# A change to a kernel

A Trainium2 kernel in Tile for eight cores. Each change is traced through the code before it is run; then its result is given, and at the end why.

## The inputs

From the reference program:

~~~python
D_MODEL = 1024
BATCH = 1
SEQ = 1024
DEPTH = 1
N_HEADS_A = 16
N_KV_A = 2
HEAD_DIM_A = 64
GROUP_A = N_HEADS_A // N_KV_A
CMP_BLOCK = 32
CMP_STRIDE = 16
CMP_HIDDEN = 128
SEL_BLOCK = 64
SEL_TOPK = 16
WINDOW = 512
Q_BLOCK = 128
N_HEADS_R = 4
KEY_DIM_R = 128
VAL_DIM_R = 256
RET_CHUNK = 128
D_FF = ((8 * D_MODEL + 767) // 768) * 256
ROPE_THETA = 10000.0
EPS = 1e-6
NEG = -1e30
BIG = 1e9
W_Q_A = N_HEADS_A * HEAD_DIM_A
W_KV_A = 3 * 2 * N_KV_A * HEAD_DIM_A
W_G_A = 3 * N_HEADS_A
W_Q_R = N_HEADS_R * KEY_DIM_R
W_K_R = N_HEADS_R * KEY_DIM_R
W_V_R = N_HEADS_R * VAL_DIM_R
W_G_R = N_HEADS_R * VAL_DIM_R
W_MERGE = 2 * D_MODEL
IN_WIDTHS = (W_Q_A, W_KV_A, W_G_A, W_Q_R, W_K_R, W_V_R, W_G_R, W_MERGE)
IN_SPLITS = tuple(int(v) for v in np.cumsum(IN_WIDTHS)[:-1])
N_IN = sum(IN_WIDTHS)
kernel_name = "nsa_retention_gated_hybrid_block"
_drawn_inputs = setup_float32
def setup_float32(seed: int = 0) -> dict:
    key = jax.random.key(0)
    ks = jax.random.split(key, 20)
    f32 = jnp.float32
    L = DEPTH
    nrm = lambda k, shape, s: jax.random.normal(k, shape, f32) * s
    gain = lambda k: 1.0 + 0.1 * jax.random.normal(k, (L, D_MODEL), f32)
    cmp_in = CMP_BLOCK * HEAD_DIM_A
    return {
        "x": jax.random.normal(ks[0], (BATCH, SEQ, D_MODEL), f32),
        "g_pre_mix": gain(ks[1]),
        "w_in": nrm(ks[2], (L, D_MODEL, N_IN), D_MODEL ** -0.5),
        "cmp_pos_k": nrm(ks[3], (L, CMP_BLOCK, HEAD_DIM_A), 0.1),
        "cmp_w1_k": nrm(ks[4], (L, cmp_in, CMP_HIDDEN), cmp_in ** -0.5),
        "cmp_w2_k": nrm(ks[5], (L, CMP_HIDDEN, HEAD_DIM_A), CMP_HIDDEN ** -0.5),
        "cmp_pos_v": nrm(ks[6], (L, CMP_BLOCK, HEAD_DIM_A), 0.1),
        "cmp_w1_v": nrm(ks[7], (L, cmp_in, CMP_HIDDEN), cmp_in ** -0.5),
        "cmp_w2_v": nrm(ks[8], (L, CMP_HIDDEN, HEAD_DIM_A), CMP_HIDDEN ** -0.5),
        "w_branch_a": nrm(ks[9], (L, N_HEADS_A * HEAD_DIM_A, D_MODEL), (N_HEADS_A * HEAD_DIM_A) ** -0.5),
        "w_branch_b": nrm(ks[10], (L, N_HEADS_R * VAL_DIM_R, D_MODEL), (N_HEADS_R * VAL_DIM_R) ** -0.5),
        "w_out": nrm(ks[11], (L, D_MODEL, D_MODEL), D_MODEL ** -0.5),
        "g_post_mix": gain(ks[12]),
        "g_pre_ffn": gain(ks[13]),
        "w_ffn_gate": nrm(ks[14], (L, D_MODEL, D_FF), D_MODEL ** -0.5),
        "w_ffn_up": nrm(ks[15], (L, D_MODEL, D_FF), D_MODEL ** -0.5),
        "w_ffn_down": nrm(ks[16], (L, D_FF, D_MODEL), D_FF ** -0.5),
        "g_post_ffn": gain(ks[17]),
    }
def setup_float32(seed=0):
    import zlib
    import numpy as np
    out = dict(_drawn_inputs(seed))
    spreads = {}
    factors = {'cmp_pos_k': 8.0}
    for name, (base, spread) in spreads.items():
        noise = np.random.default_rng([zlib.crc32(name.encode()), seed]).standard_normal(out[name].shape)
        drawn = base * np.exp(spread * noise) if base else spread * noise
        out[name] = __import__('jax').numpy.asarray(drawn.astype(out[name].dtype))
    for name, factor in factors.items():
        out[name] = (out[name] * factor).astype(out[name].dtype)
    return out
def setup_inputs():
    return {k: jnp.asarray(v).astype(jnp.bfloat16) for k, v in setup_float32(0).items()}
~~~

## The kernel

This version passes the check below. Lines that stand in the diff are not repeated here, as marked.

~~~python
from contextlib import ExitStack
import numpy as np
import ml_dtypes
import concourse.bass as bass
import concourse.tile as tile
from concourse import mybir
from concourse.kernels.custom_comms.mesh import (
    tile_mesh_allgather_device,
    tile_mesh_alltoall_device,
)
BF = mybir.dt.bfloat16
F32 = mybir.dt.float32
ACT = mybir.ActivationFunctionType
ALU = mybir.AluOpType
AX = mybir.AxisListType
GROUPS = [list(range(8))]
NPBF = ml_dtypes.bfloat16
S = 1024
D = 1024
P = 128
KT = 8
NT = 8
DFF = 2816
FT = DFF // P
EPS = 1e-6
NEG = -1e30
O_KV = 1024
O_GA = O_KV + 768
O_QR = O_GA + 48
O_KR = O_QR + 512
O_VR = O_KR + 512
O_GR = O_VR + 1024
O_M = O_GR + 1024
def input_shard_spec():
    return {}
def _tables():
    pos = np.arange(S, dtype=np.float64)
    def rope(d):
        half = d // 2
        inv = (10000.0 ** (-np.arange(half, dtype=np.float64) * 2.0 / d))
        ang = (pos[None, :] * inv[:, None])
        c, s = np.cos(ang), np.sin(ang)
        return np.concatenate([c, c], 0), np.concatenate([s, s], 0)
    c64, s64 = rope(64)
    c128, s128 = rope(128)
    cs = np.stack([
        np.concatenate([c64, c64], 0),
        np.concatenate([s64, s64], 0),
        c128, s128], 1)
    def rot_t(d):
        half = d // 2
        r = np.zeros((d, d))
        for i in range(half):
            r[i, i + half] = -1.0
            r[i + half, i] = 1.0
        return r.T
    r64 = np.zeros((P, P))
    r64[:64, :64] = rot_t(64)
    r64[64:, 64:] = rot_t(64)
    kk = np.arange(P)[:, None]
    qq = np.arange(P)[None, :]
    m_diag_q = np.where(qq.T.reshape(-1, 1) >= kk.reshape(1, -1), 0.0, NEG)
    m_edge_k = np.where(kk > qq, 0.0, NEG)
    m_edge_q = m_edge_k.T
    mats = np.concatenate([
        np.eye(P), r64, rot_t(128),
        m_diag_q, m_edge_q], 1)
    n = np.arange(64)
    t = np.arange(S)
    valid = (n[None, :] * 16 + 31 <= t[:, None]) & (n[None, :] < 63)
    mc = np.where(valid, 0.0, NEG)
    mcq = mc.reshape(NT, P, 64).transpose(1, 0, 2).reshape(P, NT * 64)
    mck = np.full((P, NT, P), NEG)
    mck[:64] = mc.T.reshape(64, NT, P)
    mck = mck.reshape(P, NT * P)
    i = np.arange(P, dtype=np.float64)
    rt = np.zeros((8, P, 2 * P + 2), np.float32)
    sc = 128.0 ** -0.5
    for c in range(8):
        h = c // 2
        lg = np.log1p(-(2.0 ** (-5.0 - h)))
        diff = i[:, None] - i[None, :]
        dec = np.where(diff >= 0, np.exp(lg * np.maximum(diff, 0)), 0.0)
        rt[c, :, 0:P] = dec.T * sc
        rt[c, :, P:2 * P] = (np.exp(lg * (i + 1.0)) * sc)[None, :]
        rt[c, :, 2 * P] = np.exp(lg * (P - 1.0 - i))
        rt[c, :, 2 * P + 1] = np.exp(lg * P)
    return (cs.astype(NPBF), mats.astype(NPBF),
            np.concatenate([mcq, mck], 1).astype(NPBF), rt)
def kernel(tc, ins, outs):
    nc = tc.nc
    cs_np, mats_np, mc_np, rt_np = _tables()
    d_cs = nc.inline_tensor(cs_np, name="t_rope")
    d_mats = nc.inline_tensor(mats_np, name="t_mats")
    d_mc = nc.inline_tensor(mc_np, name="t_cmask")
    d_rt = nc.inline_tensor(rt_np, name="t_ret")
    x = ins["x"][0]
    w_in = ins["w_in"][0].rearrange("(k p) c -> p k c", p=P)
    pid = nc.sync.partition_id()
    grp = nc.sync.snap(pid // 4)
    tg = nc.sync.snap(pid % 4)
    pv = nc.vector.partition_id()
    g4v = nc.vector.snap((pv // 4) * 4)
    pa = nc.scalar.partition_id()
    g4a = nc.scalar.snap((pa // 4) * 4)
    with ExitStack() as es:
# ... lines 107 to 114 stand in the diff
        tc.swap_default_side()
        at = aes.enter_context(tc.sbuf_pool(name="at", bufs=1))
        fr = fes.enter_context(tc.sbuf_pool(name="fr", bufs=1))
        tmp = fes.enter_context(tc.sbuf_pool(name="tmp", bufs=2))
        tc.swap_default_side()
        nhalf = con.tile([P, 1], F32, name="nhalf")
        nc.gpsimd.memset(nhalf[:], -0.5)
        x2 = []
        for t in range(2):
            xt = fr.tile([P, D], BF, name="x2_%d" % t)
            nc.sync.dma_start(out=xt[:], in_=x[bass.ds(tg * 256 + t * P, P), :])
            x2.append(xt)
        mats = con.tile([P, 5 * P], BF, name="mats")
        nc.scalar.dma_start(out=mats[:], in_=d_mats[:, :])
        ident = mats[:, 0:P]
        r64 = mats[:, P:2 * P]
        r128 = mats[:, 2 * P:3 * P]
        mdq = mats[:, 3 * P:4 * P]
        meq = mats[:, 4 * P:5 * P]
# ... lines 134 to 144 stand in the diff
        kvo = [O_KV + j * 128 + grp * 64 for j in range(6)]
        c0 = chunk(wp, [(0, wcol(kvo[0], 64), 64), (64, wcol(kvo[1], 64), 64),
                        (128, wcol(kvo[2], 64), 64), (192, wcol(kvo[4], 64), 64),
                        (768, wcol(kvo[3], 64), 64), (832, wcol(kvo[5], 64), 64),
                        (896, wcol(O_GA + grp * 24, 24), 24),
                        (256, wcol(grp * 512, 512), 512)])
        cs = fr.tile([P, 4, 256], BF, name="cs")
        nc.sync.dma_start(out=cs[:], in_=d_cs[:, :, bass.ds(tg * 256, 256)])
        xown = con.tile([P, D], BF, name="xown")
        c1 = chunk(wp, [(0, wcol(O_QR + grp * 256, 256), 256), (256, wcol(O_KR + grp * 256, 256), 256),
                        (512, wcol(O_VR + grp * 512, 512), 512)])
        nc.sync.dma_start(out=xown[:], in_=x[bass.ds(tg * 256 + grp * P, P), :])
        pn = at.tile([32, 2, 64], BF, name="pn")
        nc.scalar.dma_start(out=pn[:, 0, :], in_=ins["cmp_pos_k"][0])
        nc.scalar.dma_start(out=pn[:, 1, :], in_=ins["cmp_pos_v"][0])
        cw1 = at.tile([P, 32, P], BF, name="cw1")
        nc.sync.dma_start(out=cw1[0:64], in_=ins["cmp_w1_k"][0].rearrange("(l d) h -> d l h", d=64))
        nc.sync.dma_start(out=cw1[64:128], in_=ins["cmp_w1_v"][0].rearrange("(l d) h -> d l h", d=64))
        cw2 = at.tile([P, 2, 64], BF, name="cw2")
        nc.sync.dma_start(out=cw2[:, 0, :], in_=ins["cmp_w2_k"][0])
        nc.sync.dma_start(out=cw2[:, 1, :], in_=ins["cmp_w2_v"][0])
        mcm = at.tile([P, NT * 64 + NT * P], BF, name="mcm")
        nc.sync.dma_start(out=mcm[:], in_=d_mc[:, :])
        mcq = mcm[:, 0:NT * 64]
# ... lines 169 to 176 stand in the diff
        nc.vector.tensor_copy(gpre[:], pg[:])
        def rms_r(src, n_scale, post=1.0, junk=None):
            ss = sm.tile([P, 1], F32, name="ss")
            nc.scalar.activation(out=junk, in_=src, func=ACT.Square, accum_out=ss[:])
            r = sm.tile([P, 1], F32, name="r")
            nc.vector.tensor_scalar(out=r[:], in0=ss[:], scalar1=n_scale * n_scale / D / (post * post), scalar2=EPS / (post * post), op0=ALU.mult, op1=ALU.add)
            r2 = sm.tile([P, 1], F32, name="r2")
            nc.gpsimd.tensor_tensor(out=r2[:], in0=r[:], in1=nhalf[:], op=ALU.pow)
            return r2
        def norm_t(src, dst, gcol, xs, junk=None):
            r = rms_r(src[:], 1.0, junk=(xs[:] if junk is None else junk))
            nc.vector.tensor_scalar_mul(out=xs[:], in0=src[:], scalar1=r[:])
            pt = ps1.tile([P, KT, P], BF, name="pt", tag="mm")
            for k in range(KT):
                nc.tensor.transpose(pt[:, k, :], xs[:, k * P:(k + 1) * P], ident)
            nc.vector.tensor_tensor(out=dst, in0=pt[:], in1=gcol.unsqueeze(2).to_broadcast([P, KT, P]), op=ALU.mult)
        h2 = fr.tile([P, KT, 256], BF, name="h2")
        kvs = fr.tile([P, 768], BF, name="kvs")
# ... lines 195 to 204 stand in the diff
            zb = tmp.tile([P, 2, 256], BF, name="zb")
            nc.scalar.mul(out=zb[:], in_=pz[:], mul=scale)
            pr = ps1.tile([P, 2, 256], F32, name="pr", tag="mm")
            nc.tensor.matmul(pr[:], rot, zb[:], start=True, stop=True)
            t1 = tmp.tile([P, 2, 256], BF, name="t1")
            nc.vector.tensor_mul(t1[:], zb[:], cs[:, 2 * tbl, :].unsqueeze(1).to_broadcast([P, 2, 256]))
            t2 = tmp.tile([P, 2, 256], BF, name="t2")
            nc.vector.tensor_mul(t2[:], pr[:], cs[:, 2 * tbl + 1, :].unsqueeze(1).to_broadcast([P, 2, 256]))
            return zb, t1, t2
        zb, t1, t2 = pair(c0, 0, 0, r64, 1.0)
        nc.vector.tensor_add(kvs[0:64, 0:256], t1[0:64, 0, :], t2[0:64, 0, :])
# ... lines 216 to 258 stand in the diff
        kwh = at.tile([P, S], BF, name="kwh")
        kcm_a = at.tile([67, P], BF, name="kcm_a")
        kcmh = at.tile([P, 64], BF, name="kcmh")
        for b, t in ((0, kcm_a), (1, ks_a), (2, kw_a)):
            nc.gpsimd.memset(t[:, :] if b == 0 else t[64:67, :], 0.0)
            idc = at.tile([P, 1], F32, name="idc%d" % b)
# ... lines 265 to 279 stand in the diff
        nc.vector.tensor_copy(v4(kwh[64:128, :]), kvr[64:128, bass.ds(g4v, 4), 256:512])
        vs_n = at.tile([P, NT, 65], BF, name="vs_n")
        vw_n = at.tile([P, NT, 65], BF, name="vw_n")
        nc.gpsimd.memset(vs_n[:, :, 64:65], 1.0)
        nc.gpsimd.memset(vw_n[:, :, 64:65], 1.0)
        for t in range(2):
            for o, vt in ((0, vs_n), (64, vw_n)):
                nc.scalar.copy(out=vt[:].rearrange("p (a t) d -> p a t d", t=2)[:, :, t, 0:64], in_=kvr[:, bass.ds(g4a, 4), 512 + t * P + o:512 + t * P + o + 64])
        qT = at.tile([P, S], BF, name="qT")
        qa = at.tile([67, 2, S], BF, name="qa")
        nc.vector.tensor_copy(v4(qT[:]), qrv[:, bass.ds(g4v, 4), :])
        nc.vector.tensor_copy(v4(qa[0:64, 0, :]), qrv[0:64, bass.ds(g4v, 4), :])
        nc.vector.tensor_copy(v4(qa[0:64, 1, :]), qrv[64:128, bass.ds(g4v, 4), :])
        vc_n = at.tile([P, 65], BF, name="vc_n")
        nc.gpsimd.memset(vc_n[:], 0.0)
        nc.gpsimd.memset(vc_n[0:64, 64:65], 1.0)
        ph = [ps1.tile([P, 63], F32, name="ph%d" % a, tag="mm") for a in range(2)]
# ... lines 297 to 307 stand in the diff
        nc.vector.tensor_mul(hq[:], hq[:], hx[:])
        hth = at.tile([P, 2, 63], F32, name="hth")
        nc.scalar.activation(out=hth[:], in_=hq[:], func=ACT.Tanh, scale=float(np.sqrt(2.0 / np.pi)))
        hid = at.tile([P, 2, 63], BF, name="hid")
        nc.vector.scalar_tensor_tensor(out=hid[:], in0=hth[:], scalar=1.0, in1=hx[:], op0=ALU.add, op1=ALU.mult)
        pk = ps1.tile([64, 63], F32, name="pk", tag="mm")
        nc.tensor.matmul(pk[:], cw2[:, 0, :], hid[:, 0, :], start=True, stop=True)
        nc.vector.tensor_scalar_mul(out=kcm_a[0:64, 0:63], in0=pk[:], scalar1=0.5)
        nc.vector.tensor_scalar_mul(out=kcmh[64:128, 0:63], in0=pk[:], scalar1=0.5)
        pk2 = ps1.tile([63, 64], F32, name="pk2", tag="mm")
        nc.tensor.matmul(pk2[:], hid[:, 1, :], cw2[:, 1, :], start=True, stop=True)
        nc.vector.tensor_scalar_mul(out=vc_n[0:63, 0:64], in0=pk2[:], scalar1=0.5)
        qr_t = at.tile([P, S], BF, name="qr_t")
        kr_t = at.tile([P, S], BF, name="kr_t")
        nc.scalar.copy(out=v4(qr_t[:]), in_=rrv[:, bass.ds(g4a, 4), 0:256])
        nc.scalar.copy(out=v4(kr_t[:]), in_=rrv[:, bass.ds(g4a, 4), 256:512])
        vr_n = at.tile([P, NT, P], BF, name="vr_n")
# ... lines 325 to 331 stand in the diff
        Rb = at.tile([P, P], BF, name="Rb")
        fes.close()
        wp2 = es.enter_context(tc.sbuf_pool(name="wp2", bufs=2, reuse_waits="tile"))
# ... lines 335 to 348 stand in the diff
                qs = tmp.tile([P, P], BF, name="qs")
                nc.gpsimd.tensor_tensor(out=qs[:], in0=qr_t[:, cl], in1=rt[:, P:2 * P], op=ALU.mult)
# ... lines 351 to 415 stand in the diff
                    nc.tensor.matmul(st[:, u], ka[:, j * P:(j + 1) * P], qa[:, :, qsl], start=True, stop=(mk != 3))
                    if mk == 3:
                        nc.tensor.matmul(st[:, u], ident, mck[:, qsl].unsqueeze(1).to_broadcast([P, 2, P]), start=False, stop=True)
                nc.scalar.activation(out=pt_all[:, g0:g0 + len(gr_)], in_=st[:, 0:len(gr_)], func=ACT.Exp)
                for u, (ka, j, mk) in enumerate(gr_):
                    v = pt_all[:, g0 + u]
                    if mk == 1:
# ... lines 423 to 491 stand in the diff
        gpm = con.tile([P, D], BF, name="gpm")
        nc.scalar.dma_start(out=gpm[:], in_=ins["g_post_mix"][0:1, :].to_broadcast([P, D]))
        gpf = con.tile([P, D], BF, name="gpf")
        nc.scalar.dma_start(out=gpf[:], in_=ins["g_post_ffn"][0:1, :].to_broadcast([P, D]))
        yr = con.tile([P, D], BF, name="yr")
        for h in range(4):
            rv = ret_all[:, 2 * h:2 * h + 2, :].rearrange("p a b -> p (a b)")
            st6 = sm.tile([P, 6], F32, name="st6")
            nc.vector.bn_stats(st6[:], rv)
            mv = sm.tile([P, 2], F32, name="mv")
            nc.vector.bn_aggr(mv[:], st6[:])
            rs = sm.tile([P, 1], F32, name="rs")
            nc.vector.tensor_scalar(out=rs[:], in0=mv[:, 1:2], scalar1=EPS, scalar2=4.0, op0=ALU.add, op1=ALU.mult)
            rs2 = sm.tile([P, 1], F32, name="rs2")
            nc.gpsimd.tensor_tensor(out=rs2[:], in0=rs[:], in1=nhalf[:], op=ALU.pow)
            rn = tmp.tile([P, 256], BF, name="rn")
            nc.vector.tensor_scalar(out=rn[:], in0=rv, scalar1=mv[:, 0:1], scalar2=rs2[:], op0=ALU.subtract, op1=ALU.mult)
            nc.vector.tensor_mul(yr[:, h * 256:(h + 1) * 256], rn[:], sg[:, h * 256:(h + 1) * 256])
        def transposed(src, dst):
            pt = ps1.tile([P, KT, P], BF, name="ptt", tag="mm")
            for k in range(KT):
                nc.tensor.transpose(pt[:, k, :], src[:, k * P:(k + 1) * P], ident)
            nc.scalar.copy(out=dst[:], in_=pt[:])
# ... lines 515 to 537 stand in the diff
            nc.vector.scalar_tensor_tensor(out=t[:], in0=pz[:], scalar=r[:], in1=gb[:], op0=ALU.mult, op1=ALU.mult)
            nc.vector.tensor_add(dst[:], t[:], res[:])
        pmx = ps2.tile([P, 1024], F32, name="pmx", tag="sp")
# ... lines 541 to 546 stand in the diff
        xs1 = con.tile([P, D], BF, name="xs1")
        norm_t(x1, h2T[:], gpre[:, 8:16], xs1)
        fT = con.tile([P, FT, P], BF, name="fT")
# ... lines 550 to 557 stand in the diff
                    for k in range(KT):
                        nc.tensor.matmul(pz[:, u, :], ww[f // 8][:, k, (f % 8) * P:(f % 8 + 1) * P], h2T[:, k, :], start=(k == 0), stop=(k == KT - 1))
            th = tmp.tile([P, 4, P], BF, name="thf")
            nc.scalar.activation(out=th[:, 0:n], in_=pgt[:, 0:n], func=ACT.Tanh, scale=0.5)
            sgf = tmp.tile([P, 4, P], F32, name="sgf")
# ... lines 563 to 568 stand in the diff
                nc.tensor.matmul(pf[:, hf * 512:(hf + 1) * 512], fT[:, k, :], wd[k // 8][:, k % 8, hf * 512:(hf + 1) * 512], start=(k == 0), stop=(k == FT - 1))
        xo = con.tile([P, D], BF, name="xo")
        post(pf, gpf, x1, xo)
        xall = con.tile([P, 8, D], BF, name="xall")
        tile_mesh_allgather_device(tc, xall[:], xo[:], "R p f -> S p R f", replica_groups=GROUPS)
        ov = outs[0][0].rearrange("(t g p) f -> g p t f", g=2, p=P)
        nc.sync.dma_start(out=ov[0], in_=xall[:, 0:4, :])
        nc.scalar.dma_start(out=ov[1], in_=xall[:, 4:8, :])
~~~

## The check

Each version is built for the chip and then run in the instruction-level simulator with its race detector on. The run must end, and the outputs must be finite and agree with the reference within bounds. A version can fail by a data race, a semaphore race, a deadlock, NaN or inf, wrong values, a read of memory that it has not written, or a refusal by the build. The simulator fills memory that was never written with NaN and refuses most reads of bytes that still belong to an earlier tile. Tile gives a tile its slot at its first write; tiles of one tag take their slots in the order in which the code first writes them, while other ready work may be reordered; a deadlock over slots is found when the kernel is built.

## Change 1, to the kernel above

~~~diff
--- before.py
+++ after.py
@@ -107,8 +107,9 @@
         con = es.enter_context(tc.sbuf_pool(name="con", bufs=1))
         wp = es.enter_context(tc.sbuf_pool(name="wp", bufs=5))
         sm = es.enter_context(tc.sbuf_pool(name="sm", bufs=4))
-        ps1 = es.enter_context(tc.psum_pool(name="ps1", bufs=3))
+        ps1 = es.enter_context(tc.psum_pool(name="ps1", bufs=2))
         ps2 = es.enter_context(tc.psum_pool(name="ps2", bufs=2))
+        psf = es.enter_context(tc.psum_pool(name="psf", bufs=1))
         pso = es.enter_context(tc.psum_pool(name="pso", bufs=1))
         aes = ExitStack()
         fes = ExitStack()
@@ -134,11 +135,19 @@
         gn = con.tile([16, P], BF, name="gn")
         nc.scalar.dma_start(out=gn[0:8, :], in_=ins["g_pre_mix"][0].rearrange("(k p) -> k p", p=P))
         nc.scalar.dma_start(out=gn[8:16, :], in_=ins["g_pre_ffn"][0].rearrange("(k p) -> k p", p=P))
-        seq = {"n": 0}
         def chunk(pool, parts):
             t = pool.tile([P, 8, 1024], BF, name="wch")
             for dst, src, n in parts:
                 nc.sync.dma_start(out=t[:, 0:src.shape[1], dst:dst + n], in_=src)
+            return t
+        stream = []
+        def wload(pool, src):
+            t = pool.tile([P, 8, 1024], BF, name="wch")
+            for k in range(src.shape[1]):
+                d = nc.sync.dma_start(out=t[:, k, 0:src.shape[2]], in_=src[:, k, :])
+                if len(stream) >= 3:
+                    tc.add_manual_dep(d.ins, stream[-3].ins.name, mybir.DependencyInfo(mybir.DependencyClass.Sync, mybir.DependencyReason.DATA), reason="short DMA queue")
+                stream.append(d)
             return t
         def wcol(off, n):
             return w_in[:, :, bass.ds(off, n)]
@@ -169,8 +178,6 @@
         mck = mcm[:, NT * 64:]
         rt = con.tile([P, 2 * P + 2], F32, name="rt")
         nc.sync.dma_start(out=rt[:], in_=d_rt[bass.ds(pid, 1), :, :].rearrange("a p f -> (a p) f"))
-        wgr = chunk(wp, [(0, w_in[:, :, O_GR:O_GR + 1024], 1024)])
-        wm = [chunk(wp, [(0, w_in[:, :, O_M + j * 1024:O_M + (j + 1) * 1024], 1024)]) for j in range(2)]
         pg = ps1.tile([P, 16], BF, name="pg", tag="mm")
         nc.tensor.transpose(pg[:], gn[:], ident[0:16, 0:16])
         gpre = con.tile([P, 16], BF, name="gpre")
@@ -195,10 +202,19 @@
         qsnd = fr.tile([P, 8, 256], BF, name="qsnd")
         rsnd = fr.tile([P, 8, 512], BF, name="rsnd")
         vsnd = fr.tile([P, 8, 2, 134], BF, name="vsnd")
+        kvr = fr.tile([P, 8, 768], BF, name="kvr")
+        qrv = fr.tile([P, 8, 256], BF, name="qrv")
+        rrv = fr.tile([P, 8, 512], BF, name="rrv")
+        vrv = fr.tile([P, 8, 268], BF, name="vrv")
+        ces = ExitStack()
+        cc = ces.enter_context(tc.collective(replica_groups=GROUPS, shared_outs=[kvr[:], qrv[:], rrv[:], vrv[:]], sems=4))
+        def a2a(n, out, in_):
+            inc = cc.remote_dma_broadcast_einops(out, in_, remote_sem=cc.sems[n], rearrange="R p S f -> S p R f")
+            cc.wait_inc(cc.sems[n], inc, acquire=[out])
         for t in range(2):
             norm_t(x2[t], h2[:, :, t * P:(t + 1) * P], gpre[:, 0:8], x2[t], rsnd[:, 2 * t:2 * t + 2, :].rearrange("p a b -> p (a b)"))
         def pair(w, col, tbl, rot, scale):
-            pz = ps1.tile([P, 2, 256], F32, name="pz", tag="mm")
+            pz = ps2.tile([P, 2, 256], F32, name="pz", tag="sp")
             for u in range(2):
                 for k in range(KT):
                     nc.tensor.matmul(pz[:, u, :], w[:, k, col + u * P:col + (u + 1) * P], h2[:, k, :], start=(k == 0), stop=(k == KT - 1))
@@ -216,43 +232,46 @@
         nc.scalar.copy(out=kvs[64:128, 0:256], in_=zb[64:128, 0, :])
         nc.vector.tensor_add(kvs[:, 256:512], t1[:, 1, :], t2[:, 1, :])
         for t in range(2):
-            pz = ps1.tile([P, 152], F32, name="pzn", tag="mm")
+            pz = psf.tile([P, 152], F32, name="pzn", tag="fl")
             for k in range(KT):
                 nc.tensor.matmul(pz[:], h2[:, k, t * P:(t + 1) * P], c0[:, k, 768:920], start=(k == 0), stop=(k == KT - 1))
             nc.vector.tensor_copy(kvs[:, 512 + t * P:512 + (t + 1) * P], pz[:, 0:128])
             for gg in range(2):
                 nc.scalar.activation(out=vsnd[:, gg * 4:gg * 4 + 4, t, 128:134], in_=pz[:, 128:152].rearrange("p (s c) -> p s c", s=4), func=ACT.Tanh, scale=0.5)
-        kvr = fr.tile([P, 8, 768], BF, name="kvr")
-        tile_mesh_allgather_device(tc, kvr[:], kvs[:], "R p f -> S p R f", replica_groups=GROUPS)
+        cc.wait_inc(cc.sems[0], cc.remote_dma_broadcast_einops(kvr[:], kvs[:], remote_sem=cc.sems[0], repeat="R p f -> S p R f"), acquire=[kvr[:]])
         for j in range(2):
             zb, t1, t2 = pair(c0, 256 + j * 256, 0, r64, 0.125)
             dst = qsnd[:].rearrange("p (g s) f -> p g s f", g=2)[:, :, 2 * j:2 * j + 2, :]
             nc.vector.tensor_tensor(out=dst, in0=t1[:].unsqueeze(1).to_broadcast([P, 2, 2, 256]), in1=t2[:].unsqueeze(1).to_broadcast([P, 2, 2, 256]), op=ALU.add)
-        qrv = fr.tile([P, 8, 256], BF, name="qrv")
-        tile_mesh_alltoall_device(tc, qrv[:], qsnd[:], replica_groups=GROUPS)
+        a2a(1, qrv[:], qsnd[:])
         for j in range(2):
             zb, t1, t2 = pair(c1, j * 256, 1, r128, 1.0)
             dst = rsnd[:].rearrange("p (g s b) f -> p g s b f", g=2, s=2)
             for b in range(2):
                 nc.vector.tensor_tensor(out=dst[:, :, :, b, j * 256:(j + 1) * 256], in0=t1[:].unsqueeze(1).to_broadcast([P, 2, 2, 256]), in1=t2[:].unsqueeze(1).to_broadcast([P, 2, 2, 256]), op=ALU.add)
         for t in range(2):
-            pz = ps1.tile([P, 512], F32, name="pzv", tag="mm")
+            pz = psf.tile([P, 512], F32, name="pzv", tag="fl")
             for k in range(KT):
                 nc.tensor.matmul(pz[:], h2[:, k, t * P:(t + 1) * P], c1[:, k, 512:1024], start=(k == 0), stop=(k == KT - 1))
             for gg in range(2):
                 nc.scalar.copy(out=vsnd[:, gg * 4:gg * 4 + 4, t, 0:128], in_=pz[:].rearrange("p (s c) -> p s c", s=4))
-        rrv = fr.tile([P, 8, 512], BF, name="rrv")
-        tile_mesh_alltoall_device(tc, rrv[:], rsnd[:], replica_groups=GROUPS)
-        vrv = fr.tile([P, 8, 268], BF, name="vrv")
-        tile_mesh_alltoall_device(tc, vrv[:], vsnd[:].rearrange("p s t f -> p s (t f)"), replica_groups=GROUPS)
+        a2a(2, rrv[:], rsnd[:])
+        a2a(3, vrv[:], vsnd[:].rearrange("p s t f -> p s (t f)"))
+        ces.close()
         hTo = con.tile([P, KT, P], BF, name="hTo")
         norm_t(xown, hTo[:], gpre[:, 0:8], x2[0])
         pp = ps1.tile([P, 32], BF, name="pp", tag="mm")
         nc.tensor.transpose(pp[:], pn[:].rearrange("l a d -> l (a d)"), ident[0:32, 0:32])
         posT = at.tile([P, 32], BF, name="posT")
         nc.vector.tensor_copy(posT[:], pp[:])
-        kcA = at.tile([P, 64, 16], BF, name="kcA")
-        kcB = at.tile([P, 64, 16], BF, name="kcB")
+        kcT = at.tile([P, 64, 16], BF, name="kcT")
+        pbz = ps1.tile([P, 2, 2], F32, name="pbz", tag="mm")
+        for l in range(32):
+            for a in range(2):
+                lo = 64 * a
+                nc.tensor.matmul(pbz[:, a, 0:1], cw1[lo:lo + 64, l, :], posT[lo:lo + 64, l:l + 1], start=(l == 0 and a == 0), stop=(l == 31), skip_group_check=True)
+        hb = at.tile([P, 2], F32, name="hb")
+        nc.vector.tensor_copy(hb[:], pbz[:, :, 0])
         ks_a = at.tile([67, S], BF, name="ks_a")
         kw_a = at.tile([67, S], BF, name="kw_a")
         ksh = at.tile([P, S], BF, name="ksh")
@@ -265,15 +284,9 @@
             nc.vector.tensor_copy(idc[:], ident[:, 64 + b:65 + b])
             nc.vector.tensor_scalar_add(out=t[64:67, :], in0=t[64:67, :], scalar1=idc[64:67, :])
         nc.gpsimd.memset(kcmh[:], 0.0)
-        kvg = kvr[:, bass.ds(g4v, 4), :]
         def v4(t):
             return t.rearrange("p (a b) -> p a b", a=4)
-        for a, t in ((0, kcA), (1, kcB)):
-            for tt in range(4):
-                nc.vector.tensor_tensor(
-                    out=t[:, tt * 16:(tt + 1) * 16, :],
-                    in0=kvr[:, bass.ds(g4v + tt, 1), 0:256].rearrange("p a (n m) -> p (a n) m", m=16),
-                    in1=posT[:, a * 16:a * 16 + 16].unsqueeze(1).to_broadcast([P, 16, 16]), op=ALU.add)
+        nc.vector.tensor_copy(v4(kcT[:].rearrange("p n m -> p (n m)")), kvr[:, bass.ds(g4v, 4), 0:256])
         nc.vector.tensor_copy(v4(ks_a[0:64, :]), kvr[0:64, bass.ds(g4v, 4), 256:512])
         nc.vector.tensor_copy(v4(ksh[64:128, :]), kvr[0:64, bass.ds(g4v, 4), 256:512])
         nc.vector.tensor_copy(v4(kw_a[0:64, :]), kvr[64:128, bass.ds(g4v, 4), 256:512])
@@ -297,11 +310,11 @@
         for l in range(32):
             for a in range(2):
                 lo = 64 * a
-                src = kcA[lo:lo + 64, 0:63, l] if l < 16 else kcB[lo:lo + 64, 1:64, l - 16]
+                src = kcT[lo:lo + 64, 0:63, l] if l < 16 else kcT[lo:lo + 64, 1:64, l - 16]
                 nc.tensor.matmul(ph[a][:], cw1[lo:lo + 64, l, :], src, start=(l == 0), stop=(l == 31))
         hx = at.tile([P, 2, 63], F32, name="hx")
         for a in range(2):
-            nc.scalar.copy(out=hx[:, a, :], in_=ph[a][:])
+            nc.vector.tensor_scalar_add(out=hx[:, a, :], in0=ph[a][:], scalar1=hb[:, a:a + 1])
         hq = at.tile([P, 2, 63], F32, name="hq")
         nc.vector.tensor_mul(hq[:], hx[:], hx[:])
         nc.vector.tensor_scalar(out=hq[:], in0=hq[:], scalar1=0.044715, scalar2=1.0, op0=ALU.mult, op1=ALU.add)
@@ -325,7 +338,7 @@
         thg = at.tile([P, NT, 6], BF, name="thg")
         for t in range(2):
             nc.scalar.copy(out=vr_n[:].rearrange("p (a t) d -> p a t d", t=2)[:, :, t, :], in_=vrv[:, bass.ds(g4a, 4), t * 134:t * 134 + 128])
-            nc.scalar.copy(out=thg[:].rearrange("p (a t) d -> p a t d", t=2)[:, :, t, :], in_=vrv[:, bass.ds(g4a, 4), t * 134 + 128:t * 134 + 134])
+            nc.scalar.activation(out=thg[:].rearrange("p (a t) d -> p a t d", t=2)[:, :, t, :], in_=vrv[:, bass.ds(g4a, 4), t * 134 + 128:t * 134 + 134], func=ACT.Copy, scale=0.5, bias=0.5)
         rsend = con.tile([P, NT, P], BF, name="rsend")
         ysend = con.tile([P, NT, P], BF, name="ysend")
         R = at.tile([P, P], F32, name="R")
@@ -335,14 +348,34 @@
         tc.swap_default_side()
         tmp = aes.enter_context(tc.sbuf_pool(name="atmp", bufs=2, reuse_waits="tile"))
         tc.swap_default_side()
+        def rows(name):
+            return ins[name][0].rearrange("(k p) c -> p k c", p=P)
+        wgr = wload(wp, w_in[:, :, O_GR:O_GR + 1024])
+        wm = [wload(wp, w_in[:, :, O_M + j * 1024:O_M + (j + 1) * 1024]) for j in range(2)]
+        wb = wload(wp2, rows("w_branch_b"))
+        wa = wload(wp2, rows("w_branch_a"))
+        wo = wload(wp, rows("w_out"))
+        gate_d, up_d, down_d = rows("w_ffn_gate"), rows("w_ffn_up"), rows("w_ffn_down")
+        wg, wu, wd = [], [], []
+        def ffn_load(src, lst, pool, c_, n_):
+            lst.append(wload(pool, src[:, :, c_:c_ + n_]))
+        ffn_load(gate_d, wg, wp, 0, 1024)
+        ret_all = con.tile([P, 8, P], BF, name="ret_all")
+        yaT = con.tile([P, 8, P], BF, name="yaT")
+        ces = ExitStack()
+        cc2 = ces.enter_context(tc.collective(replica_groups=GROUPS, shared_outs=[ret_all[:], yaT[:]], sems=2))
+        def a2b(n, out, in_):
+            inc = cc2.remote_dma_broadcast_einops(out, in_, remote_sem=cc2.sems[n], rearrange="R p S f -> S p R f")
+            cc2.wait_inc(cc2.sems[n], inc, acquire=[out])
         def slot(i):
             return 4 * (i % 2) + i // 2
         def retention(i):
             cl = slice(i * P, (i + 1) * P)
-            pi = ps1.tile([P, P], F32, name="pi", tag="mm")
-            nc.tensor.matmul(pi[:], kr_t[:, cl], qr_t[:, cl], start=True, stop=True)
+            ra = ps1.tile([P, 4, P], F32, name="ra", tag="mm")
+            pi, pu, pkt = ra[:, 0, :], ra[:, 1, :], ra[:, 2, :].bitcast(BF)[:, 0:P]
+            nc.tensor.matmul(pi, kr_t[:, cl], qr_t[:, cl], start=True, stop=True)
             inn = tmp.tile([P, P], BF, name="inn")
-            nc.vector.tensor_mul(inn[:], pi[:], rt[:, 0:P])
+            nc.vector.tensor_mul(inn[:], pi, rt[:, 0:P])
             po = ps1.tile([P, P], F32, name="po", tag="mm")
             nc.tensor.matmul(po[:], inn[:], vr_n[:, i, :], start=True, stop=(i == 0))
             if i > 0:
@@ -351,65 +384,72 @@
                 nc.tensor.matmul(po[:], qs[:], Rb[:], start=False, stop=True)
             nc.scalar.copy(out=rsend[:, slot(i), :], in_=po[:])
             if i < NT - 1:
-                pkt = ps1.tile([P, P], BF, name="pkt", tag="mm")
-                nc.tensor.transpose(pkt[:], kr_t[:, cl], ident)
+                nc.tensor.transpose(pkt, kr_t[:, cl], ident)
                 kn = tmp.tile([P, P], BF, name="kn")
-                nc.vector.tensor_scalar_mul(out=kn[:], in0=pkt[:], scalar1=rt[:, 2 * P:2 * P + 1])
-                pu = ps1.tile([P, P], F32, name="pu", tag="mm")
-                nc.tensor.matmul(pu[:], kn[:], vr_n[:, i, :], start=True, stop=True)
+                nc.vector.tensor_scalar_mul(out=kn[:], in0=pkt, scalar1=rt[:, 2 * P:2 * P + 1])
+                nc.tensor.matmul(pu, kn[:], vr_n[:, i, :], start=True, stop=True)
                 if i == 0:
-                    nc.vector.tensor_copy(R[:], pu[:])
+                    nc.vector.tensor_copy(R[:], pu)
                 else:
-                    nc.vector.scalar_tensor_tensor(out=R[:], in0=R[:], scalar=rt[:, 2 * P + 1:2 * P + 2], in1=pu[:], op0=ALU.mult, op1=ALU.add)
+                    nc.vector.scalar_tensor_tensor(out=R[:], in0=R[:], scalar=rt[:, 2 * P + 1:2 * P + 2], in1=pu, op0=ALU.mult, op1=ALU.add)
                 nc.gpsimd.tensor_copy(Rb[:], R[:])
-        def attention(i):
+        nms = []
+        for b in range(2):
+            nm = at.tile([P, 2, 67], BF, name="nm%d" % b)
+            nc.gpsimd.memset(nm[:], 0.0)
+            nms.append(nm)
+        def j_first(i):
+            return max(0, i - 4)
+        def max_pass(i):
             qsl = slice(i * P, (i + 1) * P)
             W = (i + 1) * P
-            j0 = max(0, i - 4)
+            j0 = j_first(i)
+            nm = nms[i % 2]
             pmx = tmp.tile([P, 2, 4], F32, name="pmx")
             segs = []
-            for u, c0 in enumerate(range(0, W, 512)):
-                n = min(512, W - c0)
-                segs.append((ks_a, ksh, c0, n, mdq if c0 + n == W else None, n - P, u))
+            for u, c in enumerate(range(0, W, 512)):
+                n = min(512, W - c)
+                o = nm[:, :, 65:66] if W <= 512 else pmx[:, :, u:u + 1]
+                segs.append([(ks_a, ksh, c, n, mdq if c + n == W else None, n - P, o)])
+            cmp_seg = (kcm_a, kcmh, 0, 64, mcq[:, i * 64:(i + 1) * 64], 0, nm[:, :, 64:65])
             if i - j0 == 4:
-                segs.append((kw_a, kwh, (j0 + 1) * P, 512, mdq, 384, 2))
-                segs.append((kw_a, kwh, j0 * P, P, meq, 0, 3))
+                segs.append([(kw_a, kwh, (j0 + 1) * P, 512, mdq, 384, pmx[:, :, 2:3])])
+                segs.append([(kw_a, kwh, j0 * P, P, meq, 0, pmx[:, :, 3:4]), cmp_seg])
             else:
-                segs.append((kw_a, kwh, 0, W, mdq, W - P, 2))
-            segs.append((kcm_a, kcmh, 0, 64, mcq[:, i * 64:(i + 1) * 64], 0, 4))
-            nm = tmp.tile([P, 2, 67], BF, name="nm")
-            nc.gpsimd.memset(nm[:, :, 0:64], 0.0)
-            for ka, kh, c0, n, mk, mo, col in segs:
-                pss = [ps1.tile([P, 512], F32, name="sp%d" % h, tag="mm") for h in range(2)]
-                if mk is not None:
-                    mw = mk.shape[1]
-                    for h in range(2):
-                        nc.tensor.matmul(pss[h][:, mo:mo + mw], ident, mk, start=True, stop=False, skip_group_check=True)
-                nc.tensor.matmul(pss[0][:, 0:n], qT[0:64, qsl], ka[0:64, c0:c0 + n], start=(mk is None), stop=True, skip_group_check=True)
-                nc.tensor.matmul(pss[1][:, 0:n], qT[64:128, qsl], kh[64:128, c0:c0 + n], start=(mk is None), stop=True, skip_group_check=True)
+                segs.append([(kw_a, kwh, 0, W, mdq, W - P, nm[:, :, 66:67])])
+                segs.append([cmp_seg])
+            def step(seg):
+                ps = ps2.tile([P, 2, 512], F32, name="smx", tag="sp")
+                b = 0
+                for ka, kh, c, n, mk, mo, o in seg:
+                    if mk is not None:
+                        mw = mk.shape[1]
+                        for h in range(2):
+                            nc.tensor.matmul(ps[:, h, b + mo:b + mo + mw], ident, mk, start=True, stop=False, skip_group_check=True)
+                    nc.tensor.matmul(ps[:, 0, b:b + n], qT[0:64, qsl], ka[0:64, c:c + n], start=(mk is None), stop=True, skip_group_check=True)
+                    nc.tensor.matmul(ps[:, 1, b:b + n], qT[64:128, qsl], kh[64:128, c:c + n], start=(mk is None), stop=True, skip_group_check=True)
+                    nc.vector.tensor_reduce(out=o, in_=ps[:, :, b:b + n], axis=AX.X, op=ALU.max, negate=True)
+                    b += n
+            def last():
+                if W > 512:
+                    nc.vector.tensor_tensor(out=nm[:, :, 65:67], in0=pmx[:, :, 0::2], in1=pmx[:, :, 1::2], op=ALU.min)
+                if i == 0:
+                    nc.vector.tensor_scalar_min(out=nm[:, :, 64:65], in0=nm[:, :, 64:65], scalar1=1e29)
+                pm = ps1.tile([67, 2, P], BF, name="pm", tag="mm")
                 for h in range(2):
-                    if col == 4:
-                        o = nm[:, h, 64:65]
-                    elif col < 2 and W <= 512:
-                        o = nm[:, h, 65:66]
-                    elif col >= 2 and i - j0 < 4:
-                        o = nm[:, h, 66:67]
-                    else:
-                        o = pmx[:, h, col:col + 1]
-                    nc.vector.tensor_reduce(out=o, in_=pss[h][:, 0:n], axis=AX.X, op=ALU.max, negate=True)
-            if W > 512:
-                nc.vector.tensor_tensor(out=nm[:, :, 65:67], in0=pmx[:, :, 0::2], in1=pmx[:, :, 1::2], op=ALU.min)
-            if i == 0:
-                nc.vector.tensor_scalar_min(out=nm[:, :, 64:65], in0=nm[:, :, 64:65], scalar1=1e29)
-            pm = ps1.tile([67, 2, P], BF, name="pm", tag="mm")
-            for h in range(2):
-                nc.tensor.transpose(pm[:, h, :], nm[:, h, :], ident)
-            nc.scalar.copy(out=qa[64:67, :, qsl], in_=pm[64:67, :, :])
-            tiles = [(kcm_a, 0, 3)]
-            tiles += [(ks_a, j, 1 if j == i else 0) for j in range(i + 1)]
+                    nc.tensor.transpose(pm[:, h, :], nm[:, h, :], ident)
+                nc.scalar.copy(out=qa[64:67, :, qsl], in_=pm[64:67, :, :])
+            return [lambda sg_=sg_: step(sg_) for sg_ in segs] + [last]
+        pts = {}
+        def scores(i):
+            qsl = slice(i * P, (i + 1) * P)
+            j0 = j_first(i)
+            tiles = [(ks_a, j, 1 if j == i else 0) for j in range(i + 1)]
             tiles += [(kw_a, j, 1 if j == i else (2 if j == i - 4 else 0)) for j in range(j0, i + 1)]
+            tiles += [(kcm_a, 0, 3)]
             pt_all = tmp.tile([P, 14, 2, P], BF, name="pt_all")
-            for g0 in range(0, len(tiles), 4):
+            pts[i] = pt_all
+            def step(g0):
                 gr_ = tiles[g0:g0 + 4]
                 st = ps2.tile([P, 4, 2, P], F32, name="st", tag="sp")
                 for u, (ka, j, mk) in enumerate(gr_):
@@ -423,69 +463,69 @@
                         nc.gpsimd.affine_select(out=v, in_=v, compare_op=ALU.is_ge, fill=0.0, base=0, pattern=[[0, 2], [1, P]], channel_multiplier=-1)
                     elif mk == 2:
                         nc.gpsimd.affine_select(out=v, in_=v, compare_op=ALU.is_gt, fill=0.0, base=0, pattern=[[0, 2], [-1, P]], channel_multiplier=1)
+            return [lambda g0=g0: step(g0) for g0 in range(0, len(tiles), 4)]
+        def values(i):
+            pt_all = pts.pop(i)
+            j0 = j_first(i)
+            ncmp = i + 1 + i - j0 + 1
             po = pso.tile([P, 3, 2, 65], F32, name="pov")
             for h in range(2):
-                nc.tensor.matmul(po[:, 0, h, :], pt_all[:, 0, h, :], vc_n[:], start=True, stop=True)
                 for j in range(i + 1):
-                    nc.tensor.matmul(po[:, 1, h, :], pt_all[:, 1 + j, h, :], vs_n[:, j, :], start=(j == 0), stop=(j == i))
+                    nc.tensor.matmul(po[:, 1, h, :], pt_all[:, j, h, :], vs_n[:, j, :], start=(j == 0), stop=(j == i))
                 for j in range(j0, i + 1):
-                    nc.tensor.matmul(po[:, 2, h, :], pt_all[:, i + 2 + j - j0, h, :], vw_n[:, j, :], start=(j == j0), stop=(j == i))
+                    nc.tensor.matmul(po[:, 2, h, :], pt_all[:, i + 1 + j - j0, h, :], vw_n[:, j, :], start=(j == j0), stop=(j == i))
+                nc.tensor.matmul(po[:, 0, h, :], pt_all[:, ncmp, h, :], vc_n[:], start=True, stop=True)
             sm6 = sm.tile([P, 3, 2], F32, name="sm6")
             nc.vector.tensor_scalar_max(out=sm6[:], in0=po[:, :, :, 64], scalar1=1e-30)
             rc6 = sm.tile([P, 3, 2], F32, name="rc6")
             nc.vector.reciprocal(rc6[:], sm6[:])
-            gt6 = sm.tile([P, 6], F32, name="gt6")
-            nc.vector.tensor_scalar(out=gt6[:], in0=thg[:, i, :], scalar1=0.5, scalar2=0.5, op0=ALU.mult, op1=ALU.add)
             sc6 = sm.tile([P, 3, 2], F32, name="sc6")
-            nc.vector.tensor_mul(sc6[:], rc6[:], gt6[:].rearrange("p (h b) -> p b h", b=3))
+            nc.vector.tensor_mul(sc6[:], rc6[:], thg[:, i, :].rearrange("p (h b) -> p b h", b=3))
             yv = tmp.tile([P, 6, 64], BF, name="yv")
             nc.vector.tensor_tensor(out=yv[:], in0=po[:].rearrange("p b h d -> p (b h) d")[:, :, 0:64],
                                     in1=sc6[:].rearrange("p b h -> p (b h)").unsqueeze(2).to_broadcast([P, 6, 64]), op=ALU.mult)
-            ya = tmp.tile([P, 2, 64], BF, name="ya")
-            nc.vector.tensor_add(ya[:], yv[:, 0:2, :], yv[:, 2:4, :])
-            yb = tmp.tile([P, 2, 64], BF, name="yb")
-            nc.vector.tensor_add(yb[:], ya[:], yv[:, 4:6, :])
-            py = ps1.tile([P, P], BF, name="py", tag="mm")
-            nc.tensor.transpose(py[:], yb[:].rearrange("p h d -> p (h d)"), ident)
+            py = ps1.tile([P, P], F32, name="py", tag="mm")
+            for b in range(3):
+                nc.tensor.matmul(py[:], yv[:, 2 * b:2 * b + 2, :].rearrange("p h d -> p (h d)"), ident, start=(b == 0), stop=(b == 2))
             nc.scalar.copy(out=ysend[:, slot(i), :], in_=py[:])
-        ret_all = con.tile([P, 8, P], BF, name="ret_all")
-        yaT = con.tile([P, 8, P], BF, name="yaT")
-        for i in range(NT):
-            attention(i)
-            retention(i)
-            if i == NT - 2:
-                retention(NT - 1)
-                tile_mesh_alltoall_device(tc, ret_all[:], rsend[:], replica_groups=GROUPS)
-                attention(NT - 1)
-                break
-        tile_mesh_alltoall_device(tc, yaT[:], ysend[:], replica_groups=GROUPS)
         thm = con.tile([P, 16, P], BF, name="thm")
-        for j in range(4):
-            pz = ps1.tile([P, 4, P], F32, name="pm4", tag="mm")
+        sg = con.tile([P, D], BF, name="sg")
+        def merge_gate(j):
+            pz = psf.tile([P, 4, P], F32, name="pm4", tag="fl")
             for u in range(4):
                 f = j * 4 + u
                 for k in range(KT):
                     nc.tensor.matmul(pz[:, u, :], wm[f // 8][:, k, (f % 8) * P:(f % 8 + 1) * P], hTo[:, k, :], start=(k == 0), stop=(k == KT - 1))
             nc.scalar.activation(out=thm[:, j * 4:(j + 1) * 4, :], in_=pz[:], func=ACT.Tanh, scale=0.5)
-        sg = con.tile([P, D], BF, name="sg")
-        for hf in range(2):
-            pz = ps1.tile([P, 512], F32, name="pgr", tag="mm")
+        def ret_gate(hf):
+            pz = psf.tile([P, 512], F32, name="pgr", tag="fl")
             for k in range(KT):
                 nc.tensor.matmul(pz[:], hTo[:, k, :], wgr[:, k, hf * 512:(hf + 1) * 512], start=(k == 0), stop=(k == KT - 1))
             th = tmp.tile([P, 512], BF, name="th")
             nc.scalar.activation(out=th[:], in_=pz[:], func=ACT.Tanh, scale=0.5)
             nc.vector.scalar_tensor_tensor(out=sg[:, hf * 512:(hf + 1) * 512], in0=th[:], scalar=1.0, in1=pz[:], op0=ALU.add, op1=ALU.mult)
-        wa = chunk(wp2, [(0, ins["w_branch_a"][0].rearrange("(k p) c -> p k c", p=P), 1024)])
-        wb = chunk(wp2, [(0, ins["w_branch_b"][0].rearrange("(k p) c -> p k c", p=P), 1024)])
-        wo = chunk(wp, [(0, ins["w_out"][0].rearrange("(k p) c -> p k c", p=P), 1024)])
-        gate_d = ins["w_ffn_gate"][0].rearrange("(k p) c -> p k c", p=P)
-        up_d = ins["w_ffn_up"][0].rearrange("(k p) c -> p k c", p=P)
-        wg, wu = [], []
-        for (c_, n_), pl in zip([(0, 1024), (1024, 1024), (2048, 768)], (wp, wp, wp2)):
-            wg.append(chunk(pl, [(0, gate_d[:, :, c_:c_ + n_], n_)]))
-            wu.append(chunk(pl, [(0, up_d[:, :, c_:c_ + n_], n_)]))
-        down_d = ins["w_ffn_down"][0].rearrange("(k p) c -> p k c", p=P)
-        wd = [chunk(wp, [(0, down_d[:, k0:min(FT, k0 + 8), :], 1024)]) for k0 in (0, 8, 16)]
+        fill = {3: [lambda: ret_gate(0)], 4: [lambda: ret_gate(1)], 5: [lambda: merge_gate(0)],
+                6: [lambda: merge_gate(1), lambda: merge_gate(2)], 7: [lambda: merge_gate(3)]}
+        for f in max_pass(0):
+            f()
+        for i in range(NT):
+            a_, b_ = scores(i), (max_pass(i + 1) if i + 1 < NT else [])
+            for n in range(max(len(a_), len(b_))):
+                for lst in (a_, b_):
+                    if n < len(lst):
+                        lst[n]()
+            retention(i) if i < NT - 1 else None
+            if i == NT - 2:
+                retention(NT - 1)
+                a2b(0, ret_all[:], rsend[:])
+            values(i)
+            for f in fill.get(i, []):
+                f()
+        a2b(1, yaT[:], ysend[:])
+        ces.close()
+        ffn_load(up_d, wu, wp, 0, 1024)
+        ffn_load(gate_d, wg, wp, 1024, 1024)
+        ffn_load(up_d, wu, wp, 1024, 1024)
         aes.close()
         tmp = es.enter_context(tc.sbuf_pool(name="tmp2", bufs=2, reuse_waits="tile"))
         con = es.enter_context(tc.sbuf_pool(name="back", bufs=1, reuse_waits="tile"))
@@ -515,23 +555,22 @@
         yrT = con.tile([P, KT, P], BF, name="yrT")
         transposed(yr, yrT)
         mixT = con.tile([P, KT, P], BF, name="mixT")
-        for j in range(2):
-            fs = slice(j * 4, j * 4 + 4)
-            pb_ = ps1.tile([P, 4, P], F32, name="pb_", tag="mm")
+        mb = con.tile([P, KT, P], F32, name="mb")
+        def branch(w, src, j, gate0, dst):
+            pb_ = ps2.tile([P, 4, P], F32, name="pb_", tag="sp")
             for u in range(4):
                 f = j * 4 + u
                 for k in range(KT):
-                    nc.tensor.matmul(pb_[:, u, :], wb[:, k, f * P:(f + 1) * P], yrT[:, k, :], start=(k == 0), stop=(k == KT - 1))
-            mb = tmp.tile([P, 4, P], F32, name="mb")
-            nc.vector.scalar_tensor_tensor(out=mb[:], in0=thm[:, 8 + j * 4:12 + j * 4, :], scalar=1.0, in1=pb_[:], op0=ALU.add, op1=ALU.mult)
-            pa_ = ps1.tile([P, 4, P], F32, name="pa_", tag="mm")
-            for u in range(4):
-                f = j * 4 + u
-                for k in range(KT):
-                    nc.tensor.matmul(pa_[:, u, :], wa[:, k, f * P:(f + 1) * P], yaT[:, k, :], start=(k == 0), stop=(k == KT - 1))
+                    nc.tensor.matmul(pb_[:, u, :], w[:, k, f * P:(f + 1) * P], src[:, k, :], start=(k == 0), stop=(k == KT - 1))
+            nc.vector.scalar_tensor_tensor(out=dst, in0=thm[:, gate0 + j * 4:gate0 + j * 4 + 4, :], scalar=1.0, in1=pb_[:], op0=ALU.add, op1=ALU.mult)
+        for j in range(2):
+            branch(wb, yrT, j, 8, mb[:, j * 4:j * 4 + 4, :])
+        ffn_load(gate_d, wg, wp2, 2048, 768)
+        for j in range(2):
             ma = tmp.tile([P, 4, P], F32, name="ma")
-            nc.vector.scalar_tensor_tensor(out=ma[:], in0=thm[:, fs, :], scalar=1.0, in1=pa_[:], op0=ALU.add, op1=ALU.mult)
-            nc.vector.tensor_add(mixT[:, fs, :], ma[:], mb[:])
+            branch(wa, yaT, j, 0, ma[:])
+            nc.vector.tensor_add(mixT[:, j * 4:j * 4 + 4, :], ma[:], mb[:, j * 4:j * 4 + 4, :])
+        ffn_load(up_d, wu, wp2, 2048, 768)
         def post(pz, gb, res, dst):
             t = tmp.tile([P, D], F32, name="pt_")
             r = rms_r(pz[:], 0.5, post=0.5, junk=t[:])
@@ -541,6 +580,7 @@
         for hf in range(2):
             for k in range(KT):
                 nc.tensor.matmul(pmx[:, hf * 512:(hf + 1) * 512], mixT[:, k, :], wo[:, k, hf * 512:(hf + 1) * 512], start=(k == 0), stop=(k == KT - 1))
+        wd.append(wload(wp, down_d[:, 0:8, :]))
         x1 = con.tile([P, D], F32, name="x1")
         post(pmx, gpm, xown, x1)
         h2T = con.tile([P, KT, P], BF, name="h2T")
@@ -550,8 +590,8 @@
         f0 = 0
         while f0 < FT:
             n = min(4, FT - f0)
-            pgt = ps1.tile([P, 4, P], F32, name="pgt", tag="mm")
-            pup = ps1.tile([P, 4, P], F32, name="pup", tag="mm")
+            pgu = ps2.tile([P, 2, 4, P], F32, name="pgu", tag="sp")
+            pgt, pup = pgu[:, 0], pgu[:, 1]
             for pz, ww in ((pgt, wg), (pup, wu)):
                 for u in range(n):
                     f = f0 + u
@@ -563,6 +603,9 @@
             nc.vector.scalar_tensor_tensor(out=sgf[:, 0:n], in0=th[:, 0:n], scalar=1.0, in1=pgt[:, 0:n], op0=ALU.add, op1=ALU.mult)
             nc.vector.tensor_mul(fT[:, f0:f0 + n, :], sgf[:, 0:n], pup[:, 0:n])
             f0 += n
+            if f0 == 8:
+                wd.append(wload(wp, down_d[:, 8:16, :]))
+                wd.append(wload(wp, down_d[:, 16:FT, :]))
         pf = ps2.tile([P, 1024], F32, name="pf", tag="sp")
         for hf in range(2):
             for k in range(FT):
~~~

### Trace

1. The diff, in order.
   - PSUM pools: `ps1` goes from 3 to 2 slots, and a new `psf` has 1.
   - `wload` copies a weight as one DMA per k, each with a manual dependency on the DMA three earlier.
   - `wgr` and `wm` loads move to after `fes.close()`.
   - Front collectives become `cc` with four semaphores; `kvr`, `qrv`, `rrv`, `vrv` move up.
   - `pair` moves to tag `sp`; `pzn` and `pzv` move to `fl`.
   - `kcA`/`kcB` become `kcT`, with a position bias built in `pbz` and copied to `hb`.
   - `thg` gets its scale and bias at the copy.
   - `retention` packs three products into `ra`.
   - Attention splits into `max_pass`, `scores`, `values`, with gates as `fill`.
   - The back half gets `branch`, `mb`, `pgu` and later weight loads.

2. PSUM space. `ps1` takes 2 banks. `ps2` has 2 slots sized by `st = ps2.tile([P, 4, 2, P], F32` = 4096 bytes, so 4 banks. `psf` holds at most 512 fp32, 1 bank. `pso` is 3·2·65·4 = 1560 bytes, 1 bank. The total is 8, which fits.

3. Weight slots: can the five `wp` slots cycle into a deadlock? First writes run c0, c1, wgr, wm0, wm1, then wo in c0's slot and wg0 in c1's, both last read by front projections. wu0 needs wgr, last read by `ret_gate(1)` at i=4. wg1 and wu1 need wm0 and wm1, last read by merge gates 1 and 3, which precede them. wd0 takes wo after the `pmx` product. wd1 and wd2 take wg0 and wu0 once `f0 == 8`, when f = 0..7 are done. In `wp2`, wb and wa are followed by wg2 after the wb branch and wu2 after the wa branch. Each manual dependency is only on the DMA three positions earlier. No cycle appears. The last down chunk has 22−16 = 6 rows, and `range(src.shape[1])` follows that.

4. Collectives. `a2a(1..3)` and the broadcast use `cc.sems[0]` to `[3]`, one use each; `cc2.sems[0]` and `[1]` likewise. Could one wait be met by another transfer's increments? Each semaphore has one transfer, with its increment passed to its wait and the output named in `acquire`. The shared outputs are allocated before their contexts open. The internals of `tc.collective` are not printed, so nothing further rests on them.

5. `kcT`: the copy fills 4 × 256 columns from `kvr[:, bass.ds(g4v, 4), 0:256]`. For l=0 the source is `kcT[lo:lo+64, 0:63, 0]`; for l=31 it is `kcT[..., 1:64, 15]`. The dropped position term returns through `hb[:, a:a + 1]`. By linearity the sum over l of w1·(k+pos) is the same, so the values hold.

6. `pbz`, run by hand. The line is `nc.tensor.matmul(pbz[:, a, 0:1], cw1[lo:lo + 64, l, :], posT[lo:lo + 64, l:l + 1], start=(l == 0 and a == 0)`. The tile is [128, 2, 2] fp32, 16 bytes per partition: one bank. Do the flags lose a group? Trip l=0, a=0 starts, clearing the bank's bits on all four quadrants. Trip l=0, a=1 has no start, finds its column's bit clear and overwrites. Later trips add in disjoint columns. The flags are sound.

7. The same loop, by array rows. For a=0 the operands start at partition 0 with K=64, rows 0–63; for a=1 they start at 64, rows 64–127. These are two row tiles of one tiling mode, alternating for 64 matmuls, all writing one bank and all four quadrants. Is there an order between a=0 and a=1? Both are TensorE matmuls, so Tile gives queue order only. The Trainium skill's TensorE page states that matmuls in different row groups run concurrently, with starts about 4 ns apart. The PSUM page states that different row tiles may not access one bank at the same time, that software must order them, and that the collision shows as error 1004, or silently wrong sums at 1–2 columns. Here each output is one column wide. Nothing between consecutive matmuls waits: `cw1` and `posT` are already loaded, and no read of `pbz` occurs until `hb`. So a=0 and a=1 writes can be in flight in one bank together. The neighbouring code splits such pairs: `ph` is two tiles, one per `a`. This suspicion stays open as a fault.

8. `max_pass`, the same question. `ps` is [P, 2, 512] fp32, so h=0 is one bank and h=1 the next. Rows 0–63 write only `ps[:, 0, ...]` and rows 64–127 only `ps[:, 1, ...]`. Mask products use `ident` with K=128, overlapping either row tile in the array. At i=4 the packed pair puts the edge at columns 0–127 and the compressed scores at 128–191, same row tile per bank. Those close.

9. Maxima. For i=0..3, W ≤ 512 and both results go straight to `nm` columns 65 and 66. For i=4..7, `pmx` columns 0, 1 come from two segments and 2, 3 from window and edge, so all four are written before the strided `min`. Columns 0:64 of `nm` come from the initial memset. For i=7, `max_pass` is run during i=6. Closed.

10. `scores`/`values` indices. At i=5, j0=1: 6 selected tiles, 5 window, then compressed at index 11; `ncmp` = 5+1+5−1+1 = 11. At i=7: 8+5 gives 13, the last of 14. At i=0: 2. Matches.

11. `ra`: `pi`, `pu` and the bf16 `pkt` share a bank, each a single-shot write with its own read afterwards. Clearing bits leaves data intact, and Tile orders two engines in one bank. `po` uses the second slot. `py` sums three identity products in fp32, equal to the removed adds and transpose. `thg` with 0.5·t+0.5 replaces `gt6`. These hold.

12. Back half: `pgt` and `pup` are separate banks of `pgu`; `mb` is written by the wb branches before the add. SBUF growth is small: `mb` replaces two 2 KiB buffers of the old tag.

13. Weighing: the slots, indices and semaphores seem to hold. The riskiest spot is `pbz`, where two row tiles alternate unordered in one bank, and no line separates them. The forecast is a PSUM bank conflict there, reported as a data race; the remaining doubt is whether the checker tracks TensorE against itself.

Verdict before the run: it fails with a data race (chance of passing: 30 in 100).

### Result

The version failed with a data race.

~~~text
concourse.bass_interp.WorkerRaceCondition: Worker process crashed during simulation: 2 (exit code 1), 3 (exit code 1), 4 (exit code 1), 5 (exit code 1), 6 (exit code 1), 7 (exit code 1), 8 (exit code 1)
Worker 2 raised bass_rust.PsumBankConflict: PSUM bank conflict (core 1): PE WRITE(pbz_432) and the earlier PE WRITE(pbz_432) both use PSUM bank 0, partitions 0-31, and nothing orders them: the earlier instruction is PE instruction #296 and engine PE is only synchronized with PE instructions through #270. PSUM collision: two Tensor Engine matmuls from different row tiles (stationary operands at SBUF partitions 0 and 64, tiling mode 64x128) write the same PSUM bank quadrant (partitions 0-127 and 0-127) without ordering. The PE array runs different row tiles of one tiling mode concurrently; on tr [cut]
Prior Instruction I-433 :  PE Matmult wait:S[DVE_88]>=37 out=[dt.float32@pbz_432_set:[[4, 128], [1, 1]]] in=[dt.bfloat16@posT_429_set:[[32, 64], [1, 1]], dt.bfloat16@cw1_161_set:[[4096, 64], [1, 128]]] start_tensor_calc=True stop_tensor_calc=False tile_size=(64, 128) tile_position=(0, 0) ldweights=False  layer=timed_kernel
Current Instruction I-434 :  PE Matmult out=[dt.float32@pbz_432_set+2:[[4, 128], [1, 1]]] in=[dt.bfloat16@posT_429_set+2048:[[32, 64], [1, 1]], dt.bfloat16@cw1_161_set+262144:[[4096, 64], [1, 128]]] start_tensor_calc=False stop_tensor_calc=False tile_size=(64, 128) tile_position=(64, 0) ldweights=False  layer=timed_kernel
Prior Instruction Traceback:
File "kernel.py", line 272, in kernel
nc.tensor.matmul(pbz[:, a, 0:1], cw1[lo:lo + 64, l, :], posT[lo:lo + 64, l:l + 1], start=(l == 0 and a == 0), stop=(l == 31), skip_group_check=True)
~~~

## Trying a fix

Step 7 found it: I-433 (`a` = 0, position (0, 0)) and I-434 (`a` = 1, position (64, 0)) both write `pbz_432` in bank 0, with PE synchronized only through #270. Each row tile needs its own bank, as `ph` has; waits between 64 matmuls would be the larger change.

~~~diff
--- before.py
+++ after.py
@@ -266,11 +266,12 @@
         nc.vector.tensor_copy(posT[:], pp[:])
         kcT = at.tile([P, 64, 16], BF, name="kcT")
-        pbz = ps1.tile([P, 2, 2], F32, name="pbz", tag="mm")
+        pbz = [ps1.tile([P, 1], F32, name="pbz%d" % a, tag="mm") for a in range(2)]
         for l in range(32):
             for a in range(2):
                 lo = 64 * a
-                nc.tensor.matmul(pbz[:, a, 0:1], cw1[lo:lo + 64, l, :], posT[lo:lo + 64, l:l + 1], start=(l == 0 and a == 0), stop=(l == 31), skip_group_check=True)
+                nc.tensor.matmul(pbz[a][:], cw1[lo:lo + 64, l, :], posT[lo:lo + 64, l:l + 1], start=(l == 0), stop=(l == 31))
         hb = at.tile([P, 2], F32, name="hb")
-        nc.vector.tensor_copy(hb[:], pbz[:, :, 0])
+        for a in range(2):
+            nc.vector.tensor_copy(hb[:, a:a + 1], pbz[a][:])
         ks_a = at.tile([67, S], BF, name="ks_a")
         kw_a = at.tile([67, S], BF, name="kw_a")
~~~

Two live tiles never share a bank, so each row tile writes alone and starts its own group at `l` = 0. The pair fills both `ps1` slots: `pp` is released by the `posT` copy before the first product, and the two `hb` copies free both slots before `ph` needs them. PSUM stays at 8 banks. What remains is a later fault that the early stop hid, mainly in the collectives or the weight stream. Chance of passing: 80 in 100.

The patched version passed the check.

The pass confirms that `pbz` was the only fault the check stopped on in change 1; the patched version was not run on a chip. The patch cures the fault: each row tile writes its own bank and no wait is added. It gives up one tile and one copy into `hb` for two of each, and `pbz` then takes both `ps1` slots. The rest of change 1 is kept.

## Why change 1 failed

The rule that decides it is in the Trainium skill's PSUM page: different row tiles may not write one bank at the same time, and software has to order them. Before the change `posT` was added on VectorE into `kcA` and `kcB`, and the products with `cw1` went only to the two `ph` tiles, one per `a`, each in its own bank.

The fault is not only the simulator's: for two such writes the PSUM page measured error 1004 at four or more columns and silently wrong sums at one or two, and each output here is one column wide. This kernel was not run on a chip.

The trace in hindsight. The forecast was right. Step 7 decided it, and it holds: operand starts at 0 and 64, a single bank, and no wait between neighbours.

Step 3 holds when recounted: the sixth to tenth `wp` loads are wo, wg0, wu0, wg1 and wu1, so the eleventh, wd0, takes wo's slot, and `wp2`, opened with `bufs=2`, takes wb, wa, wg2 and wu2 in that order.

Step 4 left the internals of `tc.collective` open. Step 13's doubt, whether the checker tracks TensorE against itself, is settled: it does for two row tiles of one tiling mode in one bank quadrant. The patched version changes only the `pbz` and `hb` lines, so its pass bears out the other closings in the simulator.

To carry over. When matmuls of one tiling mode whose operands start at different partitions (here 0 and 64, K=64) are made to write one PSUM tile, check that each row tile has its own bank or that a wait or an explicit drain orders writes of different row tiles to one quadrant of a bank, even where the columns are disjoint and the accumulation flags are sound.
